# Transformer block with two attention branches, gated merge and convolutional feed-forward

A Trainium2 kernel in Tile, and a series of changes to it. Each change is traced through the code, then its result is given.

The kernel normalises and modulates the input, runs two attention branches, merges them through tanh gates, and ends with a convolutional feed-forward stage and a final normalisation. Projection work is cut into generator units that `Stream` advances between the steps of the attention loop, while `late_modulation`, `up_sums` and `down_sums` are advanced beside it. Most weights are split into a high and a low `F32R` part, and `mm3` accumulates three products of them in PSUM. Results that must outlive a pool go to DRAM tiles such as `od`, `gd`, `rd`, `wd` and `td`, some of them through the list `stores`, which `begun()` empties. Semaphores come from tracked tile accesses, and a tile takes its slot once every access to the slot's previous owner has completed.

## The inputs

The reference program's inputs, by name, type and shape:

~~~text
x: float32 [1, 1024, 1024]
c: float32 [1, 1024]
w_in: float32 [1, 1024, 5128]
b_f: float32 [1, 8]
rel_bias: float32 [1, 8, 257]
w_br_fox: float32 [1, 512, 1024]
w_br_chunk: float32 [1, 512, 1024]
w_out: float32 [1, 1024, 1024]
w_up: float32 [1, 1024, 5632]
conv_w: float32 [1, 3, 5632]
conv_b: float32 [1, 5632]
w_down: float32 [1, 2816, 1024]
w_ada: float32 [1, 1024, 6144]
b_ada: float32 [1, 6144]
ln1_g: float32 [1, 1024]
ln1_b: float32 [1, 1024]
ln2_g: float32 [1, 1024]
ln2_b: float32 [1, 1024]
~~~

## The kernel

This version passes the check below. Parts that the changes do not touch are left out, as marked.

~~~python
import math
from functools import partial
from itertools import chain, count, cycle
from contextlib import ExitStack
import numpy as np
import concourse.bass as bass
import concourse.tile as tile
from concourse import mybir
from concourse._compat import with_exitstack
F32 = mybir.dt.float32
F32R = mybir.dt.float32r
AF = mybir.ActivationFunctionType
ALU = mybir.AluOpType
PSUM = bass.MemoryType.PSUM
DRAM = bass.MemoryType.DRAM
P = 128
S = 1024
D = 1024
NT = S // P
KD = D // P
H = 512
DFF = 2816
NFF = DFF // P
NHEAD = 8
DH = 64
ALPHA = 2.0 ** 0.25
EPS = 1e-5
SCALE = 1.0 / math.sqrt(DH)
NEG = -1e30
BIG = 3e38
HEAD = 8
EARLY = 3
NPAIR = NFF // 2
FIRST = 4
LAST = 6
ROWS = 4
@with_exitstack
def body(ctx, tc, a, out):
# ... lines 39 to 41 left out
    def nm(s):
        uid[0] += 1
        return f"{s}_{uid[0]}"
    def opened(**kw):
        cm = tc.tile_pool(reuse_waits="tile", **kw)
        return cm, cm.__enter__()
    const = ctx.enter_context(tc.tile_pool(name="const", bufs=1))
    small = ctx.enter_context(tc.tile_pool(name="small", bufs=4))
    dram = ctx.enter_context(tc.tile_pool(name="dram", bufs=1, space=DRAM))
    wp = ctx.enter_context(tc.tile_pool(name="wp", bufs=2))
    edge = ctx.enter_context(tc.tile_pool(name="edge", bufs=1, side="right"))
    po.memset(edge.tile([P, 56], F32, name="edge", tag="edge"), 0.0)
    def ctile(name, shape, src=None, dt=F32):
        t = const.tile(shape, dt, name=name, tag=name)
        if src is not None:
            se.dma_start(out=t, in_=src)
        return t
# ... lines 59 to 70 left out
    od = dram.tile([2, 8, P, H], F32, name="od", tag="od")
    gd = dram.tile([2, 16, P, H], F32, name="gd", tag="gd")
    xd = dram.tile([NT, P, D], F32, name="xd", tag="xd")
    hx = dram.tile([KD, P, H], F32, name="hx", tag="hx")
    md = dram.tile([HEAD, 2, P, H], F32, name="md", tag="md")
    yd = dram.tile([NPAIR, 2, P, S], F32, name="yd", tag="yd")
    sd = dram.tile([NPAIR, 3, P, H], F32, name="sd", tag="sd")
    td = dram.tile([NPAIR, 4, P, H], F32, name="td", tag="td")
    wd = dram.tile([HEAD, 4, P, H], F32, name="wd", tag="wd")
    fd = dram.tile([NHEAD * NT, P], F32, name="fd", tag="fd")
    rd = dram.tile([2 * NHEAD, S], F32, name="rd", tag="rd")
    def load_w(src, shape):
        st = wp.tile(shape, F32, name=nm("ws"), tag="ws")
        sy.dma_start(out=st, in_=src)
        return st
    def split(st, shape, pool=None):
        n = 2 if pool is None else 1
        hi = (pool or wp).tile(shape, F32R, name=nm("wh"), tag="wh", bufs=n)
        lo = (pool or wp).tile(shape, F32R, name=nm("wl"), tag="wl", bufs=n)
        se.copy(out=hi, in_=st)
        po.tensor_sub(out=lo, in0=st, in1=hi)
        return hi, lo
    def split_w(src, shape, pool=None):
        return split(load_w(src, shape), shape, pool)
    def split_scaled(pool, tag, src, row, dst, eng=None):
        st = pool.tile([P, D], F32, name=nm("ws"), tag=tag, bufs=2 if tag == "ws" else 1)
        sy.dma_start(out=st, in_=src)
        ve.tensor_tensor(out=st, in0=st, in1=row, op=ALU.mult)
        se.copy(out=dst[0], in_=st)
        (eng or po).tensor_sub(out=dst[1], in0=st, in1=dst[0])
        return dst
    def norm_scale(src, n=2, st=None):
        if st is None:
            st = small.tile([P, n, 6], F32, name=nm("st"), tag=f"st{n}", bufs=4 if n == 2 else 1)
            for i in range(n):
                ve.bn_stats(out=st[:, i, :], in_=src[:, i * D // n : (i + 1) * D // n])
        mv = small.tile([P, 2], F32, name=nm("mv"), tag="mv")
        ve.bn_aggr(out=mv, in_=st.rearrange("p a b -> p (a b)"))
        v = small.tile([P, 1], F32, name=nm("v"), tag="v")
        ve.tensor_scalar_add(v, mv[:, 1:2], EPS)
        sd = small.tile([P, 1], F32, name=nm("sd"), tag="sd")
        se.activation(out=sd, in_=mv[:, 1:2], func=AF.Sqrt, bias=epst[:, 0:1])
        y = small.tile([P, 1], F32, name=nm("y"), tag="y")
        ve.reciprocal(out=y, in_=sd)
        t = small.tile([P, 1], F32, name=nm("t"), tag="t")
        ve.scalar_tensor_tensor(out=t, in0=y, scalar=v, in1=y, op0=ALU.mult, op1=ALU.mult)
        ve.tensor_scalar(out=t, in0=t, scalar1=-0.5, scalar2=1.5, op0=ALU.mult, op1=ALU.add)
        r = small.tile([P, 1], F32, name=nm("r"), tag="r")
        ve.tensor_tensor(out=r, in0=y, in1=t, op=ALU.mult)
        return mv, r
    def normalise(dst, src, on_act=False, st=None):
        mv, r = norm_scale(src, 2, st)
        if on_act:
            b = small.tile([P, 1], F32, name=nm("nb"), tag="nb")
# ... lines 125 to 128 left out
    def ada_src(v, c0, n):
        return a["w_ada"][:, v * D + c0 : v * D + c0 + n].rearrange("(k p) n -> p k n", p=P)
    def ada_acc(acc, k, w):
        if k == 0:
            ve.tensor_scalar_mul(acc, w, cond[:, 0:1])
        else:
            ve.scalar_tensor_tensor(out=acc, in0=w, scalar=cond[:, k : k + 1], in1=acc, op0=ALU.mult, op1=ALU.add)
# ... lines 136 to 142 left out
    def ada_sums(ps, acc, n):
        for j in range(n // P):
            pe.matmul(ps[:, j : j + 1], acc[:, j * P : (j + 1) * P], ones[:, 0:1], start=True, stop=True)
    def ada_fold(ps, acc, v, c0, n, plus_one):
        ada_sums(ps, acc, n)
        ada_bias(ps, v, c0, n, plus_one)
    def ada_row(ps, row, w, n):
        for k in range(KD):
            pe.matmul(ps[0:1, 0:n], cond[:, k : k + 1], w[:, k, :], start=k == 0, stop=k == KD - 1)
        se.copy(out=row, in_=ps[0:1, 0:n])
    def ada_turn(ps, row, v, c0, n, plus_one):
        for j in range(n // P):
            pe.matmul(ps[:, j : j + 1], row[0:1, j * P : (j + 1) * P], ones[0:1, 0:1], start=True, stop=True)
        ada_bias(ps, v, c0, n, plus_one)
    def spread_row(pool, psp, v, row, scale=1.0):
        for half in range(2):
            ps = psp.tile([P, H], F32, name=nm("psrow"), tag="mm")
            for j in range(4):
                c = pool.tile([P, P], F32, name=nm("gc"), tag="gc", bufs=2)
                sl = v * KD + 4 * half + j
                ve.tensor_scalar_mul(c, ones, modc[:, sl : sl + 1])
                pe.matmul(ps[:, j * P : (j + 1) * P], c, ident, start=True, stop=True)
            se.mul(out=row[:, halves(half)], in_=ps, mul=scale)
            yield
    def transposed(psp, tag, tmpp, tiles, js, dst, sc, sh, lo_engs, hb=2):
        for i, j in enumerate(js):
            ps = psp.tile([P, H], F32, name=nm("pst"), tag=tag)
            for t in range(4):
                pe.transpose(ps[:, t * P : (t + 1) * P], tiles[t][:, j * P : (j + 1) * P], ident)
            h32 = tmpp.tile([P, H], F32, name=nm("h32"), tag="h32", bufs=hb)
# ... lines 173 to 177 left out
    def mm3(ps, wh, wl, xh, xl, start, stop):
        pe.matmul(ps, wh, xh, start=start, stop=False)
        pe.matmul(ps, wh, xl, start=False, stop=False)
        pe.matmul(ps, wl, xh, start=False, stop=stop)
    def halves(half):
        return slice(half * H, (half + 1) * H)
    order = [c for p in zip(range(HEAD), range(HEAD, 2 * HEAD)) for c in p] + list(range(2 * HEAD, NFF))
    h1_cm, h1p = opened(name="h1", bufs=1)
    h1h = [h1p.tile([P, S], F32R, name=f"h1h{k}", tag=f"h1h{k}") for k in range(KD)]
    h1l = [h1p.tile([P, S], F32R, name=f"h1l{k}", tag=f"h1l{k}") for k in range(KD)]
    es = ExitStack()
    pmm = es.enter_context(tc.tile_pool(name="pmm", bufs=3, space=PSUM, reuse_waits="tile"))
    pss = es.enter_context(tc.tile_pool(name="pss", bufs=2, space=PSUM, reuse_waits="tile"))
    pst = es.enter_context(tc.tile_pool(name="pst", bufs=2, space=PSUM, reuse_waits="tile"))
    pso = es.enter_context(tc.tile_pool(name="pso", bufs=1, space=PSUM, reuse_waits="tile"))
# ... lines 193 to 195 left out
    class Stream:
        def __init__(self, units):
            self.units = units
            self.parts = [(u, p) for u in range(len(units)) for p in units[u].parts]
            self.loaded, self.ready, self.live, self.age = [], {}, 0, 0
            self.pl = self.ps = self.cur = 0
            self.gen = None
        def load(self):
            if self.pl < len(self.parts) and self.pl - self.ps < 2:
                _, (src, shape) = self.parts[self.pl]
                self.loaded.append((load_w(src, shape), shape))
                self.pl += 1
                return True
            return False
# ... lines 210 to 217 left out
        def prime(self, u):
            while len(self.ready.get(u, [])) < len(self.units[u].parts):
                if not self.loaded:
                    self.load()
                assert self.split()
        def step(self):
            unit = self.units[self.cur]
            if self.gen is None:
                self.prime(self.cur)
                self.gen = unit.run(self.ready.pop(self.cur, []))
            cost = next(self.gen, None)
            if cost is None:
                self.live -= len(unit.parts)
                self.gen = None
                self.cur += 1
                cost = 0.0
                self.load()
            else:
                self.load()
                self.split()
            return cost
        def finish(self, upto):
            while self.cur < upto:
                self.step()
    class Unit:
        def __init__(self, parts, run, cost):
            self.parts, self.run, self.cost = parts, run, cost
    zf = const.tile([P, NT, NHEAD], F32, name="zf", tag="zf")
    v_now = {}
    qk = {}
    stores = []
    def begun():
        while stores:
            stores.pop(0)()
    def unit_v(br, grp):
        n = 264 if (br, grp) == (1, 0) else 256
        def run(ws):
            tiles = [ap0.tile([P, 2, NT, P], F32R, name=nm("vs"), tag="vs", bufs=3) for _ in range(2)]
            v_now[br, grp] = tiles
            for t in range(NT):
                ps = pmm.tile([P, H], F32, name=nm("psv"), tag="mm")
                for k in range(KD):
                    wh, wl = ws[k // 4]
                    xh, xl = h1h[k][:, t * P : (t + 1) * P], h1l[k][:, t * P : (t + 1) * P]
                    r = (wh[:, k % 4, :], wl[:, k % 4, :])
# ... lines 263 to 271 left out
                yield 2.6
        parts = [(a[f"w_v{br}{grp}"][kk], [P, 4, n]) for kk in range(2)]
        return Unit(parts, run, 20.8)
    def run_f(_):
        n = NT * NHEAD
        z = zf.rearrange("p t h -> p (t h)")
        na = fp.tile([P, n], F32, name="na", tag="na", bufs=1)
        mn = fp.tile([P, n], F32, name="mn", tag="mn", bufs=1)
# ... lines 280 to 285 left out
        ps = pst.tile([P, H], F32, name="psf", tag="t")
        pe.matmul(ps[:, 0:n], tri, mn, start=True, stop=True)
        ps2 = pst.tile([P, H], F32, name="psf2", tag="t")
        pe.matmul(ps2[:, 0:n], ones, mn, start=True, stop=True)
        off = fp.tile([P, NT, NHEAD], F32, name="off", tag="off", bufs=1)
# ... lines 291 to 294 left out
        cum = fp.tile([P, NHEAD, NT], F32, name="cum", tag="cum", bufs=1)
        ve.tensor_tensor(out=cum.rearrange("p h t -> p t h"), in0=ps[:, 0:n].rearrange("p (t h) -> p t h", t=NT),
                         in1=off, op=ALU.add)
        ps3 = pst.tile([P, H], F32, name="psf3", tag="t")
        pe.transpose(ps3[0:n, 0:P], cum.rearrange("p h t -> p (h t)"), ident)
        fr = fp.tile([n, P], F32, name="fr", tag="fr", bufs=1)
# ... lines 301 to 303 left out
    def qk_tiles(ip, which):
        dst = [ap0.tile([P, S], F32R, name=nm("qm"), tag=("qs", "m1")[which], bufs=4) for _ in range(2)]
        qk.setdefault(ip, []).append(dst)
        return dst
    def qk_half(dst, w, half):
        sl = halves(half)
        ps = pmm.tile([P, H], F32, name=nm("psq"), tag="mm")
        for k in range(KD):
# ... lines 312 to 319 left out
    def unit_qk(ip, *which):
        def run(ws):
            dst = [qk_tiles(ip, w) for w in which]
            for half in range(2):
                for i in range(len(which)):
                    yield from qk_half(dst[i], ws[i], half)
        return Unit([(a["w_qk"][2 * ip + w], [P, KD, P]) for w in which], run, 10.4 * len(which))
    gates = iter([2 * c + b for c in range(KD) for b in range(2)])
    def unit_g():
        gi = next(gates)
        def run(ws):
            wh, wl = ws[0]
            for half in range(2):
                sl = halves(half)
                ps = pmm.tile([P, H], F32, name=nm("psg"), tag="mm")
                for k in range(KD):
# ... lines 336 to 338 left out
                sg = ap0.tile([P, H], F32, name=nm("sg"), tag="sg", bufs=2)
                se.activation(out=sg, in_=ps, func=AF.Tanh, scale=0.5)
                stores.append(partial(sy.dma_start, out=gd[half, gi], in_=sg))
                yield 2.6
        return Unit([(a["w_g"][gi], [P, KD, P])], run, 10.4)
    def prep(ip, i):
        br, pr = divmod(ip, 4)
        h = 2 * pr + i
        q, m = qk[ip]
        m1 = m[i]
        m2 = ap.tile([P, S], F32R, name=nm("m2"), tag="m2", bufs=2)
        sy.dma_start(out=m2[0:DH, :].bitcast(F32), in_=m1[DH:P, :].bitcast(F32))
        sy.dma_start(out=m2[DH:P, :].bitcast(F32), in_=m1[0:DH, :].bitcast(F32))
        if br == 0:
            b = ap.tile([P, S], F32, name=nm("fb"), tag="bias")
            sy.dma_start(out=b, in_=fd.rearrange("(h t) s -> h (t s)", h=NHEAD)[h].partition_broadcast(P))
        else:
            b = ap.tile([P, 640], F32, name=nm("cb"), tag="bias")
            sy.dma_start(out=b, in_=a["rel_t"][h])
            ve.tensor_scalar_mul(b, b, 1.0 / SCALE)
            po.memset(b[0:DH, 576:640], NEG)
            po.memset(b[DH:P, 0:64], NEG)
        return q[i], m1, m2, b, br, h
    def first_block(br, qi):
        return 0 if br == 0 else max(0, qi - 4)
    masks = {}
    def masked(n, i):
        (ip, hi, g), qi = steps[n], 2 * steps[n][2] + i
        if ip < 4 and (n, i) not in masks:
            fm = ap.tile([P, P], F32, name=nm("fm"), tag="fm", bufs=5)
            po.tensor_tensor(out=fm, in0=heads[ip, hi][3][:, qi * P : (qi + 1) * P], in1=cmask, op=ALU.add)
            masks[n, i] = fm
        return masks.get((n, i))
    def scores(n_, i):
        (ip, hi_, g), hd = steps[n_], heads[steps[n_][:2]]
        q, m1, m2, bias, br, h = hd
        qi = 2 * g + i
        lo = first_block(br, qi)
        nk = (qi + 1 - lo) * P
        st = ap.tile([P, S], F32, name=nm("s"), tag="s", bufs=3)
        if nk <= H:
            parts = [(0, max(nk, 256), nk)]
        elif nk == 640 and br == 1:
            parts = [(0, 384, 384), (384, 256, 256)]
        else:
            parts = [(0, H, H), (H, max(nk - H, 256), nk - H)]
        prev = None
        for off, n, used in parts:
            ps = pss.tile([P, H], F32, name=nm("pss"), tag="s")
            qt = q[:, qi * P : (qi + 1) * P]
            ks = slice(lo * P + off, lo * P + off + n)
            pe.matmul(ps[:, 0:n], qt, m1[:, ks], start=True, stop=False)
            pe.matmul(ps[:, 0:n], qt, m2[:, ks], start=False, stop=True)
            if br == 0:
                cut = qi * P - off
                segs = [(0, min(used, cut), bias[:, off : off + min(used, cut)])] if cut > 0 else []
                if cut < used:
                    segs.append((cut, used, masked(n_, i)))
            else:
                base = 640 - nk + off
                segs = [(0, used, bias[:, base : base + used])]
            for s0_, s1_, b in segs:
                mnew = small.tile([P, 1], F32, name=nm("mx"), tag="mx", bufs=8)
# ... lines 402 to 409 left out
    def inverted(ip):
        n = 4 * NT
        ps = pst.tile([P, H], F32, name=nm("psr"), tag="t")
        pe.transpose(ps[0:n, 0:P], sums[:, 2 * ip * NT : 2 * ip * NT + n], ident)
        rt = ap.tile([n, P], F32, name=nm("rt"), tag="rt", bufs=1)
        ve.reciprocal(out=rt, in_=ps[0:n, 0:P])
        sy.dma_start(out=rd[2 * ip : 2 * ip + 4].rearrange("h (t s) -> (h t) s", t=NT), in_=rt)
    def pv_span(br, g):
        j0 = first_block(br, 2 * g)
        return j0, 2 * g + 2 - j0
    def pv_tiles(br, g):
        return [ap.tile([P, 2, 4, 256], F32R, name=nm("pt"), tag="pt", bufs=2) for _ in range((pv_span(br, g)[1] + 3) // 4)]
    def probs(hd, g, i, st, pt):
        br = hd[4]
        qi = 2 * g + i
        lo = first_block(br, qi)
        j0, nj = pv_span(br, g)
        for j in range(j0, 2 * g + 2):
            if j < lo or j > qi:
                ve.memset(pt[(j - j0) // 4][:, :, (j - j0) % 4, i * P : (i + 1) * P].bitcast(F32), 0.0)
        j = lo
        while j <= qi:
            r = (j - j0) % 4
            nb = min(4 - r, qi + 1 - j)
            ps = pst.tile([P, H], F32, name=nm("pst"), tag="t")
# ... lines 435 to 442 left out
    def weighted(hd, g, which, pt, o32):
        br, h = hd[4], hd[5]
        vs = v_now[br, h // 4][h % 4 // 2]
        j0, nj = pv_span(br, g)
        ps = pso.tile([P, H], F32, name=nm("pso"), tag="o")
        for j in range(nj):
            for c in range(2):
                pe.matmul(ps[:, 0:256], vs[:, h % 2, j0 + j, :], pt[j // 4][:, c, j % 4, :], start=j == 0 and c == 0,
                          stop=j == nj - 1 and c == 1)
        own, other = slice(which * DH, (which + 1) * DH), slice((1 - which) * DH, (2 - which) * DH)
        tmp = ap.tile([P, 256], F32, name=nm("ot"), tag="ot", bufs=1)
        se.copy(out=tmp[own, :], in_=ps[other, 0:256])
        ve.tensor_tensor(out=o32[own, g % 2 * 256 : (g % 2 + 1) * 256], in0=ps[own, 0:256], in1=tmp[own, :], op=ALU.add)
    def late_modulation():
        pieces = [(v, half, k) for v in (2, 4, 3, 5) for half in range(2) for k in range(KD)]
        ws = {}
        def load(n):
            if n < len(pieces):
                v, half, k = pieces[n]
                ws[n] = ap.tile([P, 1, H], F32, name=nm("wa"), tag="wa", bufs=2)
                sy.dma_start(out=ws[n], in_=ada_src(v, half * H, H)[:, k : k + 1, :])
        load(0)
        yield
# ... lines 466 to 468 left out
        for n, (v, half, k) in enumerate(pieces):
            w = ws.pop(n)[:, 0, :]
            if k == 0:
                acc = ap.tile([P, H], F32, name=nm("acc"), tag="acc", bufs=1)
# ... lines 473 to 478 left out
            if k == KD - 1:
                ps = pmm.tile([P, H], F32, name=nm("psada"), tag="mm")
                ada_sums(ps, acc, H)
                yield
                ada_bias(ps, v, half * H, H, v != 3)
            yield
    def four(steps, srcs, dst):
        x = ap.tile([P, 4, H], F32, name=nm("dr"), tag="dr", bufs=1)
# ... lines 487 to 491 left out
        for n, (o, p, q, op) in enumerate(steps):
            po.tensor_tensor(out=x[:, o, :], in0=x[:, p, :], in1=x[:, q, :], op=op)
            if n:
                yield
# ... lines 496 to 498 left out
    def down_sums():
        sub = ALU.subtract
        for i in range(NPAIR):
            srcs = [a["w_down"][order[2 * i + r]].rearrange("p (j n) -> p j n", j=2) for r in range(2)]
            yield from four(((0, 1, 0, sub), (1, 3, 1, sub), (3, 3, 0, sub), (2, 2, 3, sub)), srcs, td[i])
    def up_sums():
        sub = ALU.subtract
        for c in range(HEAD):
            srcs = [a["w_up"][2 * c + b].rearrange("p (j k) n -> p j (k n)", j=2) for b in range(2)]
            yield from four(((3, 2, 3, ALU.add), (2, 0, 2, sub), (0, 3, 0, sub), (1, 1, 0, sub)), srcs, wd[c])
# ... lines 509 to 522 left out
    xt = [(s1 if t < 4 else s0).tile([P, D], F32, name=f"xt{t}", tag=f"xt{t}") for t in range(NT)]
    W = 256
    def load_x(t):
        sy.dma_start(out=xt[t], in_=a["x"][t * P : (t + 1) * P, :])
    aw = {}
    def load_ada(v, c):
        aw[v, c] = s1.tile([P, KD, W], F32, name=nm("wa"), tag=f"wa{v}", bufs=3)
        sy.dma_start(out=aw[v, c], in_=ada_src(v, c * W, W))
    def small_ps():
        return pss.tile([P, H], F32, name=nm("psada"), tag="s")
    def first_turned(q, js):
        transposed(pst, "t", s0, xt[4 * q : 4 * q + 4], js, lambda j: (h1h[j][:, halves(q)], h1l[j][:, halves(q)]),
                   1, 0, (ve, ve), 4)
# ... lines 536 to 553 left out
    for c in range(4):
        row = None
        if c < ROWS:
            row = s1.tile([1, W], F32, name=nm("row"), tag="row", bufs=2)
            ada_row(small_ps(), row, aw[0, c], W)
        for v in (0, 1):
            if v or row is None:
                acc = s1.tile([P, W], F32, name=nm("acc"), tag=f"acc{v}", bufs=1)
# ... lines 562 to 568 left out
    for kk in range(2):
        shape = v_unit.parts[kk][1]
        hi = fp.tile(shape, F32R, name=nm("wh"), tag=f"wh{kk}")
        lo = fp.tile(shape, F32R, name=nm("wl"), tag=f"wl{kk}")
        se.copy(out=hi, in_=v_raw[kk])
        po.tensor_sub(out=lo, in0=v_raw[kk], in1=hi)
        v_ws.append((hi, lo))
    s1_cm.__exit__(None, None, None)
    ap0 = es.enter_context(tc.tile_pool(name="attn0", bufs=4, reuse_waits="tile"))
# ... lines 578 to 580 left out
    for _ in range(4):
        next(v_gen)
    for t in range(4, NT):
        normalise(xt[t], xt[t], True)
# ... lines 585 to 587 left out
    for _ in v_gen:
        pass
    stream.finish(len(first_units))
    f_cm.__exit__(None, None, None)
    ap_cm, ap = opened(name="attn", bufs=2)
    steps = [(ip, i, g) for ip, _ in plan for i in range(2) for g in range(4)]
    heads = {}
    def ensure(n):
        if n < len(steps):
            ip, i, _ = steps[n]
            if (ip, i) not in heads:
                heads[ip, i] = prep(ip, i)
    def cost_of(n):
        ip, _, g = steps[n]
        return 0.62 * pv_span(ip // 4, g)[1]
    ensure(0)
    sts = {(0, i): scores(0, i) for i in range(2)}
    o_now = {}
    done = len(first_units)
    beside = late_modulation()
    aside = chain(up_sums(), down_sums())
    for u, (ip, _) in enumerate(plan):
        upto = done + len(groups[u])
# ... lines 611 to 613 left out
        for n in range(8 * u, 8 * u + 8):
            ip, i, g = steps[n]
            hd = heads[ip, i]
            pt = pv_tiles(ip // 4, g)
            for qt in range(2):
                if n + 1 < len(steps):
                    nip, ni, ng = steps[n + 1]
                    if (nip, ni) not in heads:
                        while (nip not in qk or len(qk[nip]) < 2 or stream.cur <= done + 1) and nip != ip:
                            spent += stream.step()
                        ensure(n + 1)
                    sts[n + 1, qt] = scores(n + 1, qt)
                probs(hd, g, qt, sts.pop((n, qt)), pt)
                passed += 0.5 * cost_of(n)
                while stream.cur < upto and spent * main < passed * fill:
                    spent += stream.step()
                    begun()
                    next(beside, None)
                    next(aside, None)
            if g % 2 == 0 and i == 0:
                o_now[ip, g // 2] = ap.tile([P, H], F32, name=nm("o32"), tag="o32", bufs=2)
            weighted(hd, g, i, pt, o_now[ip, g // 2])
            if i == 1 and g % 2 == 1:
                stores.append(partial(sy.dma_start, out=od[g // 2, ip], in_=o_now.pop((ip, g // 2))))
            if n + 2 < len(steps) and steps[n + 2][:2] in heads:
                for qt in range(2):
                    masked(n + 2, qt)
            if g == 1:
                m = n + 3
                if m < len(steps):
                    nip = steps[m][0]
                    if nip == ip or (nip in qk and len(qk[nip]) == 2 and stream.cur >= done + 2):
                        ensure(m)
        stream.finish(upto)
        done = upto
        qk.pop(ip)
        if u % 2:
            inverted(ip - 1)
    begun()
    for _ in chain(beside, aside):
        pass
    ap_cm.__exit__(None, None, None)
    g1_cm, g1p = opened(name="g1", bufs=1, side="right")
    convp = g1p.tile([P, 2 * NFF, 4], F32, name="convp", tag="convp")
    se.dma_start(out=convp, in_=a["conv_p"])
    g1row = g1p.tile([P, D], F32, name="g1row", tag="g1row")
    o_cm, op_ = opened(name="o", bufs=1, side="right")
    def load_o(half, os_, pairs, pool, tag, bufs, rpool, rtag):
        for i in pairs:
            st = pool.tile([P, 2, H], F32, name=nm("ost"), tag=tag, bufs=bufs)
            sy.dma_start(out=st, in_=od[half, i : i + 2].rearrange("b p s -> p b s"))
            rt = rpool.tile([P, 2, H], F32, name=nm("ort"), tag=rtag, bufs=4)
            for h in range(2):
                row = rd.rearrange("(p h) s -> h p s", h=2)[h, i : i + 2, halves(half)]
                sy.dma_start(out=rt[h * DH : (h + 1) * DH], in_=row.partition_broadcast(DH))
            ve.tensor_tensor(out=st, in0=st, in1=rt, op=ALU.mult)
            hi = op_.tile([P, 2, H], F32R, name=nm("oh"), tag=f"oh{i}")
            lo = op_.tile([P, 2, H], F32R, name=nm("ol"), tag=f"ol{i}")
            se.copy(out=hi, in_=st)
            ve.tensor_sub(out=lo, in0=st, in1=hi)
            for b in range(2):
                os_[i + b] = (hi[:, b, :], lo[:, b, :])
    o0, o1 = {}, {}
    load_o(0, o0, (4, 6, 2), ap0, "qs", 4, ap0, "m1")
    stream.finish(len(stream.units))
    begun()
    load_o(0, o0, (0,), ap0, "qs", 4, ap0, "m1")
    es.close()
    h1_cm.__exit__(None, None, None)
    def operands(pool, name):
        return [[pool.tile([P, H], F32R, name=f"{name}{c}{k}", tag=f"{name}{c}{k}") for c in range(2)] for k in range(4)]
    ha_cm, hap = opened(name="ha", bufs=1)
    h_11, h_21 = operands(hap, "ha"), operands(hap, "hb")
    mxp = ctx.enter_context(tc.tile_pool(name="mxp", bufs=6, space=PSUM, reuse_waits="tile"))
    mxt_cm, mxt = opened(name="mxt", bufs=2, space=PSUM)
    mxb_cm, mxb = opened(name="mxb", bufs=2)
    mx_cm, mx = opened(name="mx", bufs=2)
    slots = count()
    raws = {}
    def raw(c, b, pool, tag, eng=sy):
        if (c, b) not in raws:
            st = pool.tile([P, KD, P], F32, name=nm("ws"), tag=tag, bufs=2)
            eng.dma_start(out=st, in_=a["w_up"][2 * c + b])
            raws[c, b] = [st[:, 0:4, :], st[:, 4:8, :]]
        return raws[c, b]
    def summed(c, sl, pool, tag):
        if (c, sl.start) not in raws:
            st = pool.tile([P, 2, H], F32, name=nm("ws"), tag=tag, bufs=2)
            sy.dma_start(out=st, in_=wd[c, sl].rearrange("j p n -> p j n"))
            raws[c, sl.start] = [st[:, i, :].rearrange("p (k n) -> p k n", k=4) for i in range(2)]
        return raws[c, sl.start]
    def operand(slot, tmp, x, y=None, op=None, eng=ve, lo=po):
        w = slot([P, 2, 4, P], F32R)
        if y is not None:
            t = tmp.tile([P, 4, P], F32, name=nm("wt"), tag="ht", bufs=2 if tmp is mxb else 4)
# ... lines 709 to 713 left out
    def product(w, h, ps=None):
        on = ps is not None
        if not on:
            ps = mxp.tile([P, H], F32, name=nm("psu"), tag="mm")
# ... lines 718 to 722 left out
    def head_slot(shape, dt):
        tag = ("wh", "wl")[next(slots) % 2]
        return wp.tile(shape, dt, name=nm(tag), tag=tag)
    readied = []
    def ready(c):
        if c < HEAD:
            w11, w12 = raw(c, 0, wp, "ws")
            raws.clear()
            lo = ve if c >= EARLY else po
            readied.append((operand(head_slot, mxb, w11, lo=lo), operand(head_slot, mxb, w12, lo=lo)))
    def head(c):
        w11, w12 = readied.pop(0)
        p1 = None
        for i in range(2):
            ps = product((w11, w12)[i], (h_11, h_21)[i])
            if c < EARLY:
                t = mxb.tile([P, H], F32, name=nm("mc"), tag="h32", bufs=4)
            else:
                t = yp.tile([P, H], F32, name=nm("mc"), tag="mc", bufs=3)
# ... lines 742 to 748 left out
    if True:
        def merge(half, os_, beside):
            ms = []
            held = {}
            def branch(c, b):
                if c not in held:
                    sg = mx.tile([P, 2, H], F32, name=nm("sgl"), tag="sgl", bufs=2)
                    sy.dma_start(out=sg, in_=gd[half, 2 * c : 2 * c + 2].rearrange("b p s -> p b s"))
                    held[c] = (split_w(a["w_br"][c], [P, KD, P], mx if c % 3 == 2 else None), sg)
                (bh, bl), sg = held[c]
                ps = mxp.tile([P, H], F32, name=nm("psb"), tag="mm")
                for k in range(4):
                    kk = 4 * b + k
                    mm3(ps, bh[:, kk, :], bl[:, kk, :], os_[kk][0], os_[kk][1], k == 0, k == 3)
                ve.scalar_tensor_tensor(out=sg[:, b, :], in0=sg[:, b, :], scalar=1.0, in1=ps, op0=ALU.add, op1=ALU.mult)
            for c in range(KD):
                branch(c, 1)
                branch(c, 0)
                sg = held.pop(c)[1]
                ve.tensor_tensor(out=sg[:, 0, :], in0=sg[:, 0, :], in1=sg[:, 1, :], op=ALU.add)
                mh = mx.tile([P, H], F32R, name=nm("mh"), tag=f"mh{c}", bufs=1)
                ml = mx.tile([P, H], F32R, name=nm("ml"), tag=f"ml{c}", bufs=1)
                se.copy(out=mh, in_=sg[:, 0, :])
                ve.tensor_sub(out=ml, in0=sg[:, 0, :], in1=mh)
                ms.append((mh, ml))
                for _ in range(2):
                    next(beside, None)
            return ms
        def mix(half, ms, beside, wide=None):
            ps = [
                [(mxt if t == 3 else mxp).tile([P, H], F32, name=nm("psm"), tag="tt" if t == 3 else "mm") for _ in range(2)]
                for t in range(4)
            ]
            def add(t, k, w):
                mh, ml = ms[k]
                ts = slice(t * P, (t + 1) * P)
                for n in range(2):
# ... lines 786 to 788 left out
                    pe.matmul(ps[t][n], ml[:, ts], w[0][:, ns], start=False, stop=k == KD - 1)
            late = []
            tags = cycle(("ws", "ws", "wh", "wl") if wide else ("ws",))
            for k in (0, 1, 2, 3, 4, 5, 6, 7) if wide else range(KD):
                last = wide and k >= KD - 4
                pool = wide if last else wp
                w = split_scaled(mx, next(tags), a["w_out"][k], g1row,
                                 [pool.tile([P, D], F32R, name=nm(g), tag=g) for g in ("wh", "wl")], po if last else ve)
                if last:
                    late.append((k, w))
                    continue
                for t in range(4):
                    add(t, k, w)
                for _ in range(2):
                    next(beside, None)
            for t in range(4):
                for k, w in late:
                    add(t, k, w)
            return ps
        def residual(half, ps):
            xs = []
            for t in range(4):
                tt = 4 * half + t
                xx = mx.tile([P, D], F32, name=nm("xr"), tag="xr", bufs=4)
                sy.dma_start(out=xx, in_=a["x"][tt * P : (tt + 1) * P, :])
                xs.append(xx)
            for t in range(4):
                for n in range(2):
# ... lines 817 to 820 left out
        def norms(half, xs, xn):
# ... lines 822 to 825 left out
            for t in range(4):
                po.tensor_tensor(out=xs[t], in0=xs[t], in1=l1b, op=ALU.add)
                sy.dma_start(out=xd[4 * half + t], in_=xs[t])
                yield
            for xx in xs:
                x2 = mxb.tile([P, D], F32, name=nm("x2"), tag="x2", bufs=4)
                normalise(x2, xx, True)
                xn.append(x2)
                yield
        def turned(tiles, j):
            ps = mxt.tile([P, H], F32, name=nm("pst"), tag="tt")
            for t in range(4):
                pe.transpose(ps[:, t * P : (t + 1) * P], tiles[t][:, j * P : (j + 1) * P], ident)
            h32 = mxb.tile([P, H], F32, name=nm("h32"), tag="h32", bufs=4)
# ... lines 840 to 842 left out
        def put(dst, x, y=None, op=None, e=(ve, ve, po), pool=mxb, n=2):
            if y is not None:
                t = pool.tile([P, H], F32, name=nm("ht"), tag="ht", bufs=n)
                e[0].tensor_tensor(out=t, in0=x, in1=y, op=op)
                x = t
            (e[1].copy if e[1] is se else e[1].tensor_copy)(out=dst[0], in_=x)
            e[2].tensor_sub(out=dst[1], in0=x, in1=dst[0])
            return x
# ... lines 851 to 857 left out
        def turned_1(tiles):
            for j in range(4):
                h11, h21 = [th.tile([P, H], F32, name=nm("hf"), tag="hf", bufs=4) for _ in range(2)]
# ... lines 861 to 867 left out
                put(h_t4[j], h21, t2, ALU.subtract, (ve, se, ve), th, 6)
        beside = iter(chain((None,) * 5, spread_row(mxb, mxp, 2, g1row, 0.5)))
        m0 = merge(0, o0, beside)
        load_o(1, o1, (4, 6, 2, 0), wp, "ws", 2, mx, "xr")
        l1g = mx.tile([P, D], F32, name="l1g", tag="l1g", bufs=1)
        l1b = mx.tile([P, D], F32, name="l1b", tag="l1b", bufs=1)
# ... lines 874 to 876 left out
        x0, x1 = [], []
        beside = norms(0, residual(0, ps0), x0)
        m1 = merge(1, o1, beside)
        for _ in beside:
            pass
        turned_0(x0)
        o_cm.__exit__(None, None, None)
        wide_cm, wide = opened(name="wide", bufs=4, side="right")
        ps1 = mix(1, m1, iter(()), wide)
        ready(0)
        ready(1)
        beside = norms(1, residual(1, ps1), x1)
        for c in range(EARLY):
            head(c)
        for _ in beside:
            pass
    mx_cm.__exit__(None, None, None)
    wide_cm.__exit__(None, None, None)
# ... lines 895 to 900 left out
    g2row = g1p.tile([P, D], F32, name="g2row", tag="g1row")
    beside = spread_row(th, mxp, 5, g2row)
    for c in range(EARLY, HEAD):
        head(c)
        next(beside, None)
    for _ in beside:
        pass
    th_cm.__exit__(None, None, None)
    mxb_cm.__exit__(None, None, None)
# ... lines 910 to 912 left out
    def slot(shape, dt):
        i = next(slots) % 9
        if i in (0, 5):
            return wp.tile(shape, dt, name=nm("wh"), tag="wh")
        if i in (1, 6):
            return wp.tile(shape, dt, name=nm("wl"), tag="wl")
        return ff.tile(shape, dt, name=nm("wx"), tag="wx", bufs=5)
    fu_cm, fu = opened(name="fu", bufs=2)
    us = [[fu.tile([P, S + 2], F32, name=f"u{i}{b}", tag=f"u{i}{b}", bufs=1) for b in range(2)] for i in range(2)]
# ... lines 922 to 925 left out
    def conv(c, b, y, u):
        cp = convp[:, 2 * c + b, :]
        ps = cvp.tile([P, S], F32, name=nm("pcv"), tag="cv")
# ... lines 929 to 937 left out
    def stored(eng=sy):
# ... lines 939 to 945 left out
        s2, s3, s4 = [yp.tile([P, H], F32, name=nm("sc"), tag="mc", bufs=3) for _ in range(3)]
# ... lines 947 to 951 left out
        eng.dma_start(out=yd[i, 1], in_=y1)
        for j, x in enumerate((s2, s3, s4)):
            eng.dma_start(out=sd[i, j], in_=x)
    raws.update({(order[0], 0): start[0], (order[1], 1): start[1]})
    def add(out, x, y):
        ve.tensor_tensor(out=out, in0=x, in1=y, op=ALU.add)
    class Block:
        def __init__(self, c):
            self.c = c
            self.early = c < HEAD
            if self.early:
                self.s2, self.s1 = summed(c, slice(0, 4, 3), hbp, "fs")
                self.w3, self.w7 = summed(c, slice(1, 3), wp, "ws")
                self.w22 = ff.tile([P, 4, P], F32, name=nm("s0"), tag="ht", bufs=4)
                sy.dma_start(out=self.w22, in_=a["w_up"][2 * c + 1][:, 4:8, :])
            else:
                self.w21, self.w22 = raw(c, 1, hbp, "fs")
                self.w11, self.w12 = raw(c, 0, wp, "ws")
            self.u = next(turns)
            (self.ua0, self.ua1), (self.uv0, self.uv1) = [(t[:, 2 : H + 2], t[:, H + 2 : S + 2]) for t in self.u]
            if self.early:
                self.p1 = fu.tile([P, H], F32, name=nm("p1"), tag="p1", bufs=2)
                sy.dma_start(out=self.p1, in_=md[c, 0])
                sy.dma_start(out=self.ua0, in_=md[c, 1])
        def first(self):
# ... lines 977 to 987 left out
            s1 = ff.tile([P, 4, P], F32, name=nm("s1"), tag="ht", bufs=4)
            ve.tensor_tensor(out=s1, in0=self.w21, in1=self.w22, op=ALU.add)
            self.s2 = ff.tile([P, 4, P], F32, name=nm("s2"), tag="ht", bufs=4)
# ... lines 991 to 997 left out
        def third(self):
            w = operand(slot, ff, self.w3) if self.early else operand(slot, ff, self.w12, self.s2, ALU.subtract)
            product(w, h_22, self.side)
            add(self.ua1, self.side, self.ua1)
        def seventh(self):
            w = operand(slot, ff, self.w7) if self.early else operand(slot, ff, self.w11, self.w21, ALU.subtract)
            product(w, h_t3, self.main)
            add(self.uv1, self.main, self.uv1)
        def second(self):
# ... lines 1007 to 1019 left out
            y = yp.tile([P, S], F32, name=nm("y"), tag="y", bufs=3)
# ... lines 1021 to 1043 left out
    def a_src(p, i):
        return {"P1": yd[i, 0, :, halves(0)], "P5": yd[i, 0, :, halves(1)], "P2": yd[i, 1, :, halves(0)],
                "P4": yd[i, 1, :, halves(1)], "P6": sd[i, 0], "P7": sd[i, 1], "P3": sd[i, 2]}[p]
    def b_src(i, r, c):
        return a["w_down"][(k0, k1)[r][i]][:, halves(c)]
    def parted(w, st):
        se.copy(out=w[:, 0], in_=st)
        ve.tensor_sub(out=w[:, 1], in0=st, in1=w[:, 0])
        return w
    def loaded(st, src):
        sy.dma_start(out=st, in_=src)
        return st
    def down(ps, t, w, start, stop=False, on=False):
        g, d = w
        ts = slice(t * P, (t + 1) * P)
        pe.matmul(ps[t], g[:, 0, ts], d[:, 0], start=start, stop=False, skip_group_check=on)
        pe.matmul(ps[t], g[:, 0, ts], d[:, 1], start=False, stop=False, skip_group_check=on)
        pe.matmul(ps[t], g[:, 1, ts], d[:, 0], start=False, stop=stop, skip_group_check=on)
    bank_a = [mxp.tile([P, H], F32, name=nm("psd"), tag="mm") for _ in range(4)]
    bank_b = [mxp.tile([P, H], F32, name=nm("psd"), tag="mm") for _ in range(2)]
    bank_b += [mxt.tile([P, H], F32, name=nm("psd"), tag="tt") for _ in range(2)]
    firsts = []
    for i in range(FIRST):
        g = parted(slot([P, 2, H], F32R), loaded(hbp.tile([P, H], F32, name=nm("gs"), tag="fs", bufs=2), a_src("P1", i)))
        d = parted(slot([P, 2, H], F32R), loaded(wp.tile([P, H], F32, name=nm("ws"), tag="ws"), b_src(i, 0, 0)))
# ... lines 1069 to 1076 left out
    with tc.tile_pool(name="dn", bufs=2, reuse_waits="tile") as dn:
        def pair(p, i):
            srcs = (a_src(p, i), td[i, "P5 P7 P4 P6".split().index(p)] if p in ("P5", "P6", "P7", "P4") else
                    b_src(i, *{"P1": (0, 0), "P3": (1, 1), "P2": (1, 0)}[p]))
            return [parted(dn.tile([P, 2, H], F32R, name=nm("op"), tag="op", bufs=20),
                           loaded(dn.tile([P, H], F32, name=nm("rw"), tag="rw", bufs=9), src)) for src in srcs]
        def kept(name, ps):
            tiles = []
            for t in range(4):
                x = dn.tile([P, H], F32, name=nm(name), tag=f"{name}{t}", bufs=1)
# ... lines 1087 to 1089 left out
        def residual_2(y, n, x):
            ns = halves(n)
            ve.tensor_tensor(out=x, in0=x, in1=g2row[:, ns], op=ALU.mult)
            ve.scalar_tensor_tensor(out=y[:, ns], in0=y[:, ns], scalar=ALPHA, in1=x, op0=ALU.mult, op1=ALU.add)
        def finish(t, y, st=None):
            if t < NT - 2:
                normalise(y, y, True, st)
                ve.tensor_tensor(out=y, in0=y, in1=l2g, op=ALU.mult)
                ve.tensor_tensor(out=y, in0=y, in1=l2b, op=ALU.add)
            else:
                mv, r = norm_scale(y, 2, st)
                for n in range(2):
                    ns = halves(n)
                    ve.scalar_tensor_tensor(out=y[:, ns], in0=y[:, ns], scalar=mv[:, 0:1], in1=l2g[:, ns], op0=ALU.subtract, op1=ALU.mult)
                    ve.scalar_tensor_tensor(out=y[:, ns], in0=y[:, ns], scalar=r, in1=l2b[:, ns], op0=ALU.mult, op1=ALU.add)
                    (sy, se)[n].dma_start(out=out[t * P : (t + 1) * P, ns], in_=y[:, ns])
        def sent(t, y):
            sy.dma_start(out=out[t * P : (t + 1) * P, :], in_=y)
        stats = [dn.tile([P, 2, 6], F32, name=nm("st"), tag="st", bufs=8) for _ in range(NT)]
        ys = []
        later = []
        def part(t, n, x):
            residual_2(ys[t], n, x)
            ve.bn_stats(out=stats[t][:, n, :], in_=ys[t][:, halves(n)])
        for p in products:
# ... lines 1115 to 1131 left out
            if p == "P5":
                l2g = dn.tile([P, D], F32, name="l2g", tag="l2g", bufs=1)
                l2b = dn.tile([P, D], F32, name="l2b", tag="l2b", bufs=1)
                sy.dma_start(out=l2g, in_=a["ln2_g"].partition_broadcast(P))
                sy.dma_start(out=l2b, in_=a["ln2_b"].partition_broadcast(P))
                for t in range(NT):
                    ys.append(loaded(dn.tile([P, D], F32, name=nm("yt"), tag="yt", bufs=8), xd[t]))
# ... lines 1139 to 1141 left out
            for t in range(4):
                for w in ws:
                    down(ps, t, w, False, w is ws[-1], not fresh)
                if p == "P4":
                    z = dn.tile([P, H], F32, name=nm("z"), tag="z", bufs=2)
# ... lines 1147 to 1173 left out
    def stationary(w, starts):
        k = w.shape[0] // P
        w4 = np.stack([w[:, s : s + P] for s in starts])
        return w4.reshape(len(starts), k, P, P).transpose(0, 2, 1, 3)
# ... lines 1178 to 1211 left out
def kernel(**inputs):
# ... lines 1213 to 1216 left out
    aps = {
        k[3:]: nc.dram_tensor(k, v.shape, mybir.dt.from_np(v.dtype), kind="ExternalInput").ap()
        for k, v in arrays.items()
    }
    out = nc.dram_tensor("out_0", (S, D), F32, kind="ExternalOutput").ap()
# ... lines 1222 to 1226 left out
~~~

## The check

Each version is built for the chip and then run in the instruction-level simulator with its race detector on. The run must end, and the outputs must be finite and agree with the reference within bounds. A version can fail by a data race (a PSUM bank conflict among them), a semaphore race, a deadlock, NaN or inf, wrong values, a read of memory that it has not written, or a refusal by the build. The simulator fills memory that was never written with NaN and refuses most reads of bytes that still belong to an earlier tile. Tile gives a tile its slot at its first write; tiles of one tag take their slots in the order in which the code first writes them, while other ready work may be reordered; a deadlock over slots is found when the kernel is built.

## Change 1, to the kernel above

~~~diff
--- before.py
+++ after.py
@@ -629,7 +629,6 @@
                     spent += stream.step()
                     begun()
                     next(beside, None)
-                    next(aside, None)
             if g % 2 == 0 and i == 0:
                 o_now[ip, g // 2] = ap.tile([P, H], F32, name=nm("o32"), tag="o32", bufs=2)
             weighted(hd, g, i, pt, o_now[ip, g // 2])
~~~

The change removes `next(aside, None)` from the attention loop, so that `up_sums` and `down_sums` run entirely in the later `for _ in chain(beside, aside)`. Two things are to be checked: whether every block of `wd` and `td` is written before `summed` and `pair` read it, and whether the single-buffer `dr` tile of `four` is free for each new block when the blocks follow one another directly.

`aside = chain(up_sums(), down_sums())` now has one consumer, `for _ in chain(beside, aside):`, which runs until both generators are exhausted. `up_sums` hands `wd[c]` to `four` for `HEAD` = 8 values of `c`, and `down_sums` hands it `td[i]` for `NPAIR` = 11 values of `i`. All 19 blocks are traced before `ap_cm.__exit__(None, None, None)`. `summed` reads `wd` when a `Block` is built and `pair` reads `td` inside pool `dn`, both further down. The two are tracked DRAM tiles, so each load waits for the completion of the store that it reads. Every block is written first.

`x` in `four` has tag `dr` and `bufs=1`. Both generators use `yield from four(...)`, so one call returns before the next asks for its tile, and all accesses to the old `x` stand earlier in the code. The first write of the new `x` waits for those accesses, and none of them waits for the new block. Back-to-back blocks therefore run one after another through the single slot, with pool `attn` still open and no circle.

Verdict: it passes the check.

Result: the version passed the check.

## Change 2, to the kernel above

~~~diff
--- before.py
+++ after.py
@@ -338,7 +338,7 @@
                         yield 2.6
                 sg = ap0.tile([P, H], F32, name=nm("sg"), tag="sg", bufs=2)
                 se.activation(out=sg, in_=ps, func=AF.Tanh, scale=0.5)
-                stores.append(partial(sy.dma_start, out=gd[half, gi], in_=sg))
+                se.dma_start(out=gd[half, gi], in_=sg)
                 yield 2.6
         return Unit([(a["w_g"][gi], [P, KD, P])], run, 10.4)
     def prep(ip, i):
~~~

The change issues the store of `sg` into `gd` at once on the `se` queue, instead of appending it to `stores` for a later issue on `sy`. Two things are to be checked: whether each store reads `sg` after the Tanh has written it and before its two-buffer slot is rewritten, and whether every row of `gd` has landed before `branch` loads it.

`se.activation(out=sg, in_=ps, func=AF.Tanh, scale=0.5)` writes `sg`, and the next line, `se.dma_start(out=gd[half, gi], in_=sg)`, reads it. The tracked read-after-write makes the transfer wait for the activation's completion, not merely for its place on the queue. Tag `sg` has `bufs=2`, so the third `sg` takes the first one's slot, and its Tanh waits until the first store has completed. That store stands earlier on `se` and waits for its own Tanh, not for the third `sg`, so the wait always ends.

`gates` yields 16 values, and each `unit_g` stores two halves, now before the `yield 2.6` that ends each half. Once a unit's generator is exhausted, its stores have been issued, and `stream.finish(len(stream.units))` exhausts every unit before `merge` is called. `branch` loads `gd[half, 2 * c : 2 * c + 2]` on `sy`. The Trainium skill's page on DMA says that queues do not order dependent transfers and that the full completion count does. `gd` is a tracked tile, so the load waits for that count. `begun()` still issues the `od` stores left in `stores`.

Verdict: it passes the check.

Result: the version passed the check.

## Change 3, to the kernel above

~~~diff
--- before.py
+++ after.py
@@ -651,15 +651,16 @@
             inverted(ip - 1)
     begun()
     for _ in chain(beside, aside):
-        pass
+        print("late")
     ap_cm.__exit__(None, None, None)
     g1_cm, g1p = opened(name="g1", bufs=1, side="right")
     convp = g1p.tile([P, 2 * NFF, 4], F32, name="convp", tag="convp")
     se.dma_start(out=convp, in_=a["conv_p"])
     g1row = g1p.tile([P, D], F32, name="g1row", tag="g1row")
     o_cm, op_ = opened(name="o", bufs=1, side="right")
-    def load_o(half, os_, pairs, pool, tag, bufs, rpool, rtag):
-        for i in pairs:
+    def load_o(half, pool, tag, bufs, rpool, rtag):
+        os_ = {}
+        for i in (4, 6, 2, 0):
             st = pool.tile([P, 2, H], F32, name=nm("ost"), tag=tag, bufs=bufs)
             sy.dma_start(out=st, in_=od[half, i : i + 2].rearrange("b p s -> p b s"))
             rt = rpool.tile([P, 2, H], F32, name=nm("ort"), tag=rtag, bufs=4)
@@ -673,11 +674,10 @@
             ve.tensor_sub(out=lo, in0=st, in1=hi)
             for b in range(2):
                 os_[i + b] = (hi[:, b, :], lo[:, b, :])
-    o0, o1 = {}, {}
-    load_o(0, o0, (4, 6, 2), ap0, "qs", 4, ap0, "m1")
+        return os_
+    o0 = load_o(0, ap0, "qs", 4, ap0, "m1")
     stream.finish(len(stream.units))
     begun()
-    load_o(0, o0, (0,), ap0, "qs", 4, ap0, "m1")
     es.close()
     h1_cm.__exit__(None, None, None)
     def operands(pool, name):
@@ -868,7 +868,7 @@
                 put(h_t4[j], h21, t2, ALU.subtract, (ve, se, ve), th, 6)
         beside = iter(chain((None,) * 5, spread_row(mxb, mxp, 2, g1row, 0.5)))
         m0 = merge(0, o0, beside)
-        load_o(1, o1, (4, 6, 2, 0), wp, "ws", 2, mx, "xr")
+        o1 = load_o(1, wp, "ws", 2, mx, "xr")
         l1g = mx.tile([P, D], F32, name="l1g", tag="l1g", bufs=1)
         l1b = mx.tile([P, D], F32, name="l1b", tag="l1b", bufs=1)
         sy.dma_start(out=l1g, in_=a["ln1_g"].partition_broadcast(P))
~~~

The change has `load_o` build and return its dictionary over all four pairs, loads pair 0 before `stream.finish(len(stream.units))`, and prints in the drain loop. Two things are to be checked: whether the `od` and `rd` rows of pair 0 are written before the earlier load reads them, and whether the `qs` and `m1` slots serve all four pairs ahead of the remaining stream units.

The only printed writer of `od` is the `partial(sy.dma_start, out=od[g // 2, ip], ...)` appended in the attention loop, and the `begun()` directly after the loop issues whatever is left of these. The only printed writer of `rd` is `inverted`, called inside the loop. Both stand above `load_o(0, ap0, "qs", 4, ap0, "m1")`. Moving pair 0 up crosses only `stream.finish(len(stream.units))` and the `begun()` behind it, which serves stores that the finished units append. The tracked DRAM tiles make the loads wait for the earlier stores.

Four pairs need four `qs` and four `m1` tiles, and both tags have `bufs=4`. The earlier owners are q and m1 tiles, whose readers in `prep` and `scores` are already issued. Inside `load_o` each `st` is last read by `ve.tensor_sub(out=lo, in0=st, in1=hi)`, so no slot waits for a later unit and none is kept from one. The results live in `oh{i}` and `ol{i}`, one tag per pair.

The returned dictionary has keys 0 to 7, which `branch` indexes as `kk`. `print("late")` emits no instruction, and its loop still drains both generators.

Verdict: it passes the check.

Result: the version passed the check.

## Change 4, on top of change 3

~~~diff
--- before.py
+++ after.py
@@ -489,10 +489,9 @@
         yield
         yield
         yield
-        for n, (o, p, q, op) in enumerate(steps):
+        for o, p, q, op in steps:
             po.tensor_tensor(out=x[:, o, :], in0=x[:, p, :], in1=x[:, q, :], op=op)
-            if n:
-                yield
+            yield
         sy.dma_start(out=dst.rearrange("j p n -> p j n"), in_=x)
         yield
         yield
@@ -627,7 +626,9 @@
                 passed += 0.5 * cost_of(n)
                 while stream.cur < upto and spent * main < passed * fill:
                     spent += stream.step()
-                    begun()
+                    for begin in stores[:]:
+                        begin()
+                        stores.remove(begin)
                     next(beside, None)
                     next(aside, None)
             if g % 2 == 0 and i == 0:
@@ -649,7 +650,8 @@
         qk.pop(ip)
         if u % 2:
             inverted(ip - 1)
-    begun()
+    for begin in stores:
+        begin()
     for _ in chain(beside, aside):
         print("late")
     ap_cm.__exit__(None, None, None)
@@ -677,7 +679,6 @@
         return os_
     o0 = load_o(0, ap0, "qs", 4, ap0, "m1")
     stream.finish(len(stream.units))
-    begun()
     es.close()
     h1_cm.__exit__(None, None, None)
     def operands(pool, name):
~~~

The change makes `four` yield after every step, replaces the `begun()` calls in and after the attention loop with loops over `stores`, and drops the `begun()` after `stream.finish(len(stream.units))`. Two things are to be checked: whether `up_sums` and `down_sums` still complete before `ap_cm` closes, and whether every store appended to `stores` is issued before `od` and `gd` are read.

`four` now yields after each of its four `po.tensor_tensor` steps instead of after the last three. A yield only decides when the generator is resumed, and `for _ in chain(beside, aside):` still runs it to exhaustion above `ap_cm.__exit__(None, None, None)`. `up_sums` and `down_sums` complete in time.

`stores` receives `o32` stores in the attention loop and `sg` stores in `unit_g`. The inner loop goes over a copy of the list and issues and removes each entry, and `for begin in stores:` issues the rest, after which no `od` store is appended. `od` is complete.

The stream is not. The attention loop finishes it only up to `upto`, which counts `first_units` and the units of `groups`; the units behind them run in `stream.finish(len(stream.units))`. That some are left is what this extra `finish`, with a `begun()` behind it in the earlier version, points to, since the lines that build the stream are left out. All q, k and v tiles were already consumed by `prep`, `scores` and `weighted`, so what is left is gate units. Each appends two `partial(sy.dma_start, out=gd[half, gi], in_=sg)` objects, and a partial issues nothing until it is called. With the `begun()` there removed, no later line calls them. Those `gd` rows are never written, so `branch`, loading `gd[half, 2 * c : 2 * c + 2]`, reads the simulator's NaN.

Verdict: it produces NaN or inf.

Result: the version produced NaN or inf.

~~~text
NonfiniteError: gd_88 has 65536 nan elements, 50%
~~~
